# A change to a kernel

A Trainium2 kernel in raw Bass. Each change is traced through the code before it is run; then its result is given, and at the end why.

## The inputs

From the reference program:

~~~python
D_MODEL = 1024
BATCH = 1
SEQ = 512
DEPTH = 2
DEC_BATCH = 8
DEC_SEQ = 8
PAST_LEN = 4096
PAGE_SIZE = 128
CONV_WIDTH = 512
CONV_K = 3
RET_HEADS = 4
RET_DK = 128
RET_DV = 256
RET_QK_WIDTH = RET_HEADS * RET_DK
RET_V_WIDTH = RET_HEADS * RET_DV
RET_CHUNK = 128
MEM_LEN = 256
MEM_HEADS = 4
MEM_HEAD_DIM = 128
MEM_WIDTH = MEM_HEADS * MEM_HEAD_DIM
N_BRANCH = 3
D_FF = 4 * D_MODEL
ROPE_BASE = 10000.0
LN_EPS = 1e-5
GN_EPS = 1e-6
DEEPNORM_ALPHA = (2 * DEPTH) ** 0.25
DEEPNORM_BETA = (8 * DEPTH) ** -0.25
SPLITS = (CONV_WIDTH, CONV_WIDTH, CONV_WIDTH, RET_QK_WIDTH, RET_QK_WIDTH,
          RET_V_WIDTH, RET_V_WIDTH, MEM_WIDTH, N_BRANCH * D_MODEL)
IN_WIDTH = sum(SPLITS)
kernel_name = "hybrid_conv_retention_memory_deepnorm_step"
_drawn_inputs = setup_inputs
def setup_inputs(seed: int = 0) -> dict:
    key = jax.random.key(seed)
    ks = jax.random.split(key, 24)
    f32 = jnp.float32
    nrm = lambda k, shape, scale: jax.random.normal(k, shape, f32) * scale
    return {
        "x_prompt": nrm(ks[0], (BATCH, SEQ, D_MODEL), 1.0),
        "x_sample": nrm(ks[1], (DEC_BATCH, DEC_SEQ, D_MODEL), 1.0),
        "cache_mem_k": nrm(ks[2], (DEPTH, DEC_BATCH, MEM_LEN, MEM_HEADS, MEM_HEAD_DIM), 1.0),
        "cache_mem_v": nrm(ks[3], (DEPTH, DEC_BATCH, MEM_LEN, MEM_HEADS, MEM_HEAD_DIM), 1.0),
        "state_conv": nrm(ks[4], (DEPTH, DEC_BATCH, CONV_K - 1, CONV_WIDTH), 1.0),
        "state_ret": nrm(ks[5], (DEPTH, DEC_BATCH, RET_HEADS, RET_DK, RET_DV), RET_DK ** -0.5),
        "mem_prompt": nrm(ks[6], (BATCH, MEM_LEN, D_MODEL), 1.0),
        "w_in": nrm(ks[7], (DEPTH, D_MODEL, IN_WIDTH), D_MODEL ** -0.5),
        "b_gate": nrm(ks[8], (DEPTH, N_BRANCH * D_MODEL), 0.02),
        "conv_w": nrm(ks[9], (DEPTH, CONV_K, CONV_WIDTH), CONV_K ** -0.5),
        "ret_gn_g": 1.0 + nrm(ks[10], (DEPTH, RET_V_WIDTH), 0.02),
        "w_conv_out": nrm(ks[11], (DEPTH, CONV_WIDTH, D_MODEL), CONV_WIDTH ** -0.5),
        "w_ret_out": nrm(ks[12], (DEPTH, RET_V_WIDTH, D_MODEL), RET_V_WIDTH ** -0.5),
        "w_mem_out": nrm(ks[13], (DEPTH, MEM_WIDTH, D_MODEL), MEM_WIDTH ** -0.5),
        "w_out": nrm(ks[14], (DEPTH, D_MODEL, D_MODEL), DEEPNORM_BETA * D_MODEL ** -0.5),
        "w_mem_kv": nrm(ks[15], (DEPTH, D_MODEL, 2 * MEM_WIDTH), D_MODEL ** -0.5),
        "ln1_g": 1.0 + nrm(ks[16], (DEPTH, D_MODEL), 0.02),
        "ln1_b": nrm(ks[17], (DEPTH, D_MODEL), 0.02),
        "w_up": nrm(ks[18], (DEPTH, D_MODEL, D_FF), D_MODEL ** -0.5),
        "w_down": nrm(ks[19], (DEPTH, D_FF, D_MODEL), DEEPNORM_BETA * D_FF ** -0.5),
        "ln2_g": 1.0 + nrm(ks[20], (DEPTH, D_MODEL), 0.02),
        "ln2_b": nrm(ks[21], (DEPTH, D_MODEL), 0.02),
    }
def setup_inputs(seed=0):
    import zlib
    import numpy as np
    out = dict(_drawn_inputs(seed))
    spreads = {}
    factors = {'b_gate': 8.0, 'ret_gn_g': 8.0}
    for name, (base, spread) in spreads.items():
        noise = np.random.default_rng([zlib.crc32(name.encode()), seed]).standard_normal(out[name].shape)
        drawn = base * np.exp(spread * noise) if base else spread * noise
        out[name] = __import__('jax').numpy.asarray(drawn.astype(out[name].dtype))
    for name, factor in factors.items():
        out[name] = (out[name] * factor).astype(out[name].dtype)
    return out
~~~

## The kernel

This version passes the check below. Parts that the changes do not touch are left out, as marked.

~~~python
import numpy as np
import concourse.bass as bass
from concourse import mybir
F32 = mybir.dt.float32
F32R = mybir.dt.float32r
ALU = mybir.AluOpType
ACT = mybir.ActivationFunctionType
AX = mybir.AxisListType
DEPTH = 2
D = 1024
SEQ, NB, TS = 512, 8, 8
NS = NB * TS
N = NS + SEQ
HALF = N // 2
P = 128
KT = D // P
# ... lines 17 to 28 left out
T_RQK, T_RV, T_RG, T_RO, T_KV, T_MQ, T_CC, T_CH, T_CB = 0, 8, 16, 24, 40, 48, 52, 56, 60
T_AM, T_WO, T_FF, TILES = 64, 96, 104, 168
STATE_RING = 6
SEVEN = ((0, 0), (1, 0), (None, 1), (None, 2), (1, 1), (None, 3), (None, 4))
GRP = NB // 2
GT = GRP * TS
# ... lines 35 to 37 left out
RING = 4
PIECE = KT * P
# ... lines 40 to 74 left out
def layers(nc, xT, memT, kT_cache, v_cache, conv_state, ret_state, w_in, w_conv_out, w_ret_out,
# ... lines 76 to 78 left out
    def place(name, shape, dt, offset=None):
        size = 4 * int(np.prod(shape[1:]))
        if offset is None:
            offset, at[0] = at[0], at[0] + (size + 31) // 32 * 32
        return nc.alloc_sbuf_tensor_at(name, shape, dt, offset=offset)
    def here():
        return at[0]
    stage = place("stage", [P, 2, KT, 2 * P], F32)
    w_hi = place("w_hi", [P, RING, PIECE], F32R)
# ... lines 88 to 91 left out
    b_hi = place("b_hi", [P, KT, N], F32R)
# ... lines 93 to 108 left out
    a_g = here()
# ... lines 110 to 130 left out
    mq = c_at("mq", [P, H, N], F32, 0)
    cc = c_at("cc", [P, H, N], F32, 2304)
# ... lines 133 to 143 left out
    relu = c_at("relu", [P, 2, N], F32, 0)
    relu4 = c_at("relu4", [P, 4, HALF], F32, 0)
    y = c_at("y", [P, KT, N], F32, 2 * N)
    s_hi = c_at("s_hi", [P, 4, 4, HALF], F32R, 2 * N)
    s_lo = c_at("s_lo", [P, 4, 4, HALF], F32R, 2 * N + 16 * HALF)
    x_sums = c_at("x_sum", [P, 2, N], F32, 2 * N + 32 * HALF)
    q_hi = place("q_hi", [P, 4, 4, HALF], F32R, a_bhi)
    q_lo = place("q_lo", [P, 4, 4, HALF], F32R, a_blo)
    s_raw = place("s_raw", [P, 4, HALF], F32, a_g)
    part = place("part", [P, 4, HALF], F32, a_g + 4 * 4 * HALF)
    relu_odd = place("relu_odd", [P, 2, N], F32, a_g + 4 * 8 * HALF)
# ... lines 155 to 160 stand in the diff
    tmp = place("tmp", [P, 2, N], F32)
    hist = place("hist", [P, H, NB, 2], F32)
    tail = place("tail", [P, H, 2 * (NB + 1)], F32)
# ... lines 164 to 188 left out
    gp = nc.alloc_psum_tensor("gp", [P, 4, 512], F32)
    qb = nc.alloc_psum_tensor("qb", [P, 4, 512], F32)
    def pair(par):
        return gp[:, 2 * par:2 * par + 2, 0:HALF]
    COLS = (slice(0, HALF), slice(HALF, N))
    def halves(ap):
        return ap.rearrange("p (a b) -> p a b", a=2)
# ... lines 196 to 198 left out
    pair_free = [sem(f"pair_free{i}") for i in range(2)]
    stage_full = [sem(f"stage_full{i}") for i in range(2)]
    hi_done = sem("hi_done")
# ... lines 202 to 231 left out
    mq_ready = sem("mq_ready")
    cc_in = sem("cc_in")
# ... lines 234 to 237 left out
    b_ready = sem("b_ready")
# ... lines 239 to 243 left out
    d_ready, sq_ready, sq_added = sem("d_ready"), sem("sq_ready"), sem("sq_added")
    half_sq = [sem(f"half_sq{h}") for h in range(2)]
    half_sq_added = [sem(f"half_sq_added{h}") for h in range(2)]
    half_sum = [sem(f"half_sum{h}") for h in range(2)]
# ... lines 248 to 253 left out
    s_made, s_high, s_split = sem("s_made"), sem("s_high"), sem("s_split")
    b12_in, t_made, t_high, t_split = sem("b12_in"), sem("t_made"), sem("t_high"), sem("t_split")
    raw_high, raw_split = sem("raw_high"), sem("raw_split")
    prod_done, part_in, quarter_made = sem("prod_done"), sem("part_in"), sem("quarter_made")
    act_made, act_high = sem("act_made"), sem("act_high")
# ... lines 259 to 261 left out
        eng.wait_ge(side_full[bank], use(l, bank, tag))
    def drained(eng, l, bank, tag):
        eng.wait_ge(side_free[bank], use(l, bank, tag) + 1)
# ... lines 265 to 279 stand in the diff
        return stage[:, p % 2, 4 * k_half:4 * k_half + 4, column * P:(column + 1) * P]
    def pair_landed(eng, l, g, p):
        t = first_tile(g) + 2 * p
        eng.wait_ge(stage_full[p % 2], l * (TILES * 4) + (t - t % 4) * 4 + 16)
    def seven_free(eng, l, g, p, n):
        if p == 0:
            tile_is_done(eng, l, first_tile(g) - 4 + n // 2)
        else:
            eng.wait_ge(prod_done, 7 * pair_no(l, g, p - 1) + n + 1)
    def t_sum(i):
        return qb[:, i, :].rearrange("p (k c) -> p k c", k=4)
    def relu_of(p):
        return (relu, relu_odd)[p % 2]
# ... lines 293 to 295 left out
    def _(sp):
        def load(l, t, half, src):
            sp.wait_ge(split_done, l * TILES + t + 2)
            rows = src.shape[0] * src.shape[1] // P
            sp.dma_start(stage[:, half, 0:rows, :], src.rearrange("l (k p) c -> p (l k) c", p=P)).then_inc(stage_full[half], 16)
# ... lines 301 to 340 left out
        for h in range(2):
            for k in range(KT):
                sp.wait_ge(y_ready[h], k + 1)
                sp.dma_start(yT[k * P:(k + 1) * P, COLS[h]], y[:, k, COLS[h]]).then_inc(y_out, 16)
# ... lines 345 to 351 left out
    def _(pool):
        pool.sem_inc(split_done, RING)
        def split_four(l, first, rows=(KT, KT), high_made=False, behind=None):
            n = l * TILES + first
            for s in range(RING):
                if behind is None:
                    pool.wait_ge(tile_done, n + s + 1)
                else:
                    pool.wait_ge(prod_done, 7 * behind[1] + min(2 * s + 2, 7))
                    if s == 1 and behind[0]:
                        for i in (1, 0):
                            hidden_low(l, behind[0], 2, i)
                if s % 2 == 0 and not high_made:
                    pool.wait_ge(stage_full[s // 2], l * (TILES * 4) + first * 4 + 16)
                pool.sem_inc(split_begun, 1)
                nk = rows[s // 2]
                raw = stage[:, s // 2, 0:nk, (s % 2) * P:(s % 2 + 1) * P]
                hi, lo = (w[:, s, 0:nk * P].rearrange("p (k c) -> p k c", k=nk) for w in (w_hi, w_lo))
                if not high_made:
                    nc.gpsimd.tensor_scalar(hi, raw, 1.0, 1.0, ALU.mult, ALU.mult).then_inc(hi_done, 1)
                pool.wait_ge(hi_done, n + s + 1)
                for k in range(0, nk, 2):
                    ins = nc.gpsimd.tensor_tensor(lo[:, k:k + 2, :], raw[:, k:k + 2, :],
                                                  hi[:, k:k + 2, :].bitcast(F32), ALU.subtract)
                ins.then_inc(split_done, 1)
        def raw_low(l, g, p, i):
            n = (0, 1, 4)[i]
            q = pair_no(l, g, p)
            raw = quarter(p, *SEVEN[n])
            hi, lo = seven_slot(w_hi, n), seven_slot(w_lo, n)
            pool.wait_ge(raw_high, 3 * q + i + 1)
# ... lines 383 to 385 left out
            ins.then_inc(raw_split, 1)
        def hidden_low(l, g, p, i):
            pool.wait_ge(act_high, 2 * hidden_no(l, g, p) + 2 - i)
# ... lines 389 to 395 stand in the diff
                raw_low(l, g, p, 1)
                if g and p >= 2:
                    hidden_low(l, g, p - 2, 0)
                raw_low(l, g, p, 2)
                pool.wait_ge(raw_split, 3 * pair_no(l, g, p) + 3)
                pool.wait_ge(t_made, 4 * pair_no(l, g, p) + 4)
                pool.sem_inc(hi_done, 2)
                pool.sem_inc(split_done, 2)
        def layer(l, last):
            with pool.Fori(0, T_KV // RING - 1) as it:
# ... lines 406 to 424 stand in the diff
                hi, lo = (w[:, q // 4 * 2:q // 4 * 2 + 2, k * P:(k + 1) * P] for w in (w_hi, w_lo))
                ins = nc.gpsimd.tensor_tensor(lo, stage[:, q // 4, k, :].rearrange("p (s c) -> p s c", s=2),
                                              hi.bitcast(F32), ALU.subtract)
            ins.then_inc(first_split, 1)
            if q % 4 == 3:
                pool.wait_ge(first_split, q + 1)
                pool.sem_inc(stage_full[q // 4], 16)
                pool.sem_inc(hi_done, 2)
                pool.sem_inc(split_done, 2)
# ... lines 434 to 440 left out
    def _(pe):
        mm = nc.tensor.matmul
        pe.sem_inc(tile_done, RING)
        def product(l, t, half_t, i, hi, lo, nk=KT, wait_k=None, within=None):
            pe.wait_ge(split_done, l * TILES + t + 1 + RING)
            pe.wait_ge(pair_free[i % 2], l * (TILES // 2) + half_t + 1)
            n, last = 0, None
            for k in range(nk):
                if wait_k is not None:
                    wait_k(k)
                for w, x in ((w_hi, hi), (w_hi, lo), (w_lo, hi)):
                    for half in range(2):
                        last = mm(gp[:, 2 * (i % 2) + half, 0:HALF], w[:, i % 4, k * P:(k + 1) * P],
                                  x(k, half), start=(n == 0), stop=(n == 3 * nk - 1))
                    n += 1
                if within is not None and k == nk // 2 - 1:
                    within()
            last.then_inc(tile_done, 1)
        def half_product(l, t, part):
            i = t % 2
            if part == 0:
                pe.wait_ge(split_done, l * TILES + t + 1 + RING)
                pe.wait_ge(pair_free[i], l * (TILES // 2) + t // 2 + 1)
# ... lines 464 to 480 left out
        def four_a(l, t, ks_between):
# ... lines 482 to 502 left out
            for j in (2, 3):
                may_start_a(l, t, j)
                half_rows(j, 0, *X, range(KT)).then_inc(half_done, 1)
        def four_b(l, t, bank_free):
# ... lines 507 to 514 left out
            for j in (2, 3):
                pe.wait_ge(bank_free, l * 4 + j + 1)
                half_rows(j, 1, *X, range(KT)).then_inc(tile_done, 1)
# ... lines 518 to 536 left out
        X = (tiles_of(x_hi), tiles_of(x_lo))
# ... lines 538 to 543 left out
        def average(bank, rows, start=True, stop=True):
            last = f32(qb[:, bank, 0:HALF], per_d, rows, start=start, stop=stop)
            if stop:
                last.then_inc(side_full[bank], 1)
        def norm_shift(l, x):
            pe.wait_ge(shift_sum, l * 2 + x + 1)
            for h in range(2):
                take(l, h, ("shift", x))
# ... lines 552 to 570 stand in the diff
            return f32(out, in_, ident[0:p, 0:p])
        for l in range(DEPTH):
            four_a(l, T_RQK, ks_between=lambda: norm_stats(l - 1, 1, 1) if l else None)
            four_b(l, T_RQK, rot_a)
            for i in range(4, 8):
                product(l, T_RQK + i, (T_RQK + i) // 2, i, *X)
            pe.wait_ge(short_in, l + 1)
            with pe.Fori(0, 2) as j:
                for i in (0, 2):
                    pe.wait_ge(split_done, l * TILES + j * 4 + T_RV + i + 2 + RING)
                    for t in (1, 2, 3, 4, 0):
                        first = 0 if t == 0 else NS + (t - 1) * P
                        if t == 1:
                            pe.wait_ge(pair_free[0], l * (TILES // 2) + j * 2 + (T_RV + i) // 2 + 1)
                        elif t == 0:
                            pe.wait_ge(pair_free[1], l * (TILES // 2) + j * 2 + (T_RV + i) // 2 + 1)
# ... lines 587 to 606 left out
            def scores(c):
                cols = slice(NS + c * P, NS + (c + 1) * P)
# ... lines 609 to 750 left out
            for i in range(4):
                t = T_KV + i
                pe.wait_ge(split_done, l * TILES + t + 1 + RING)
                pe.wait_ge(pair_free[i % 2], l * (TILES // 2) + t // 2 + 1)
# ... lines 755 to 761 left out
            for i in (0, 2):
                t = T_KV + 4 + i
                pe.wait_ge(split_done, l * TILES + t + 2 + RING)
                pe.wait_ge(pair_free[i // 2], l * (TILES // 2) + (T_KV + 4) // 2 + 1)
# ... lines 766 to 773 left out
            def seven_products(g, p):
# ... lines 775 to 780 left out
                def one(n, bank, rows, start):
                    hi, lo = rows
                    for k in range(4):
                        for m, (w, x) in enumerate(((w_hi, hi), (w_hi, lo), (w_lo, hi))):
                            last = mm(gp[:, bank, 0:HALF], seven_slot(w, n)[:, k, :], x[k], start=(start and k == m == 0),
                                      stop=(k == 3 and m == 2), **({} if start else {"skip_group_check": True}))
                    last.then_inc(prod_done, 1)
                pe.wait_ge(raw_split, 3 * q + 1)
                pe.wait_ge(pair_free[0], l * (TILES // 2) + half_t + 1)
                one(0, a, rows_of(0, 0), True)
# ... lines 791 to 797 stand in the diff
                pe.wait_ge(t_split, 4 * q + 2)
                pe.wait_ge(part_in, 4 * q + 1)
                one(3, a, rows_sum(1), False)
                pe.wait_ge(raw_split, 3 * q + 3)
                pe.wait_ge(part_in, 4 * q + 2)
                one(4, c, rows_sum(3), False)
                pe.wait_ge(t_split, 4 * q + 3)
                pe.wait_ge(part_in, 4 * q + 3)
                one(5, a, rows_sum(2), False)
                pe.wait_ge(t_split, 4 * q + 4)
# ... lines 808 to 814 stand in the diff
                    product(l, j * 4 + T_MQ + i, j * 2 + (T_MQ + i) // 2, i, *X)
            Z = (tiles_of(b_hi, 0), tiles_of(b_lo, 0))
            Y = (tiles_of(b_hi, 4), tiles_of(b_lo, 4))
            def gate_of(n, within=None):
                t = T_AM + 4 * (n // 2) + n % 2
                product(l, t, t // 2, n % 2, *X, within=within)
            def out_of(n):
                t = T_AM + 4 * (n // 2) + 2 + n % 2
                product(l, t, t // 2, 2 + n % 2, *(Y if n >= KT else Z), nk=4)
            pe.wait_ge(mq_ready, l * 4 + 4)
# ... lines 825 to 957 left out
    def _(act):
        act_fn = nc.scalar.activation
        for p in range(KT // 2):
            rows = slice(2 * p * P, (2 * p + 2) * P)
            act.dma_start(r[:, 2 * p:2 * p + 2, COLS[0]],
                          xT[rows, COLS[0]].rearrange("(k p) c -> p k c", p=P)).then_inc(x_in[0][p], 16)
        for q in range(KT):
            act.wait_ge(first_in[q], 16)
            hi = w_hi[:, q // 4 * 2:q // 4 * 2 + 2, q % 4 * 2 * P:(q % 4 + 1) * 2 * P]
            act_fn(hi.rearrange("p s (k c) -> p k s c", k=2),
                   stage[:, q // 4, q % 4 * 2:q % 4 * 2 + 2, :].rearrange("p k (s c) -> p k s c", s=2),
                   ACT.Copy).then_inc(first_hi, 1)
        def free_pair(ins, i):
            ins.then_inc(pair_free[i % 2], 1)
        def gate_tile(l, t, i, br, tile):
            tile_is_done(act, l, t)
# ... lines 974 to 979 stand in the diff
                return act_fn(dst[64:P, 1], src(slice(0, 64)), ACT.Copy)
            def rot_first_half(l, j):
                act.wait_ge(half_done, l * 16 + j + 1)
                act.wait_ge(rot_done, l * 8 + 2)
                turn(l, j, lambda p: gp[p, j, 0:HALF], rot4[:, j]).then_inc(rot_a, 1)
# ... lines 985 to 989 left out
            act_fn(x_short[:, :, NS:2 * NS], x_lo[:, :, 0:NS].bitcast(F32), ACT.Copy).then_inc(short_in, 1)
# ... lines 991 to 993 left out
            for j in range(4):
                tile_is_done(act, l, T_RQK + j)
                act.wait_ge(rot_a_done, l * 4 + j + 1)
                turn(l, j, lambda p: gp[p, j, 0:HALF], rot4[:, j]).then_inc(rot_in, 1)
                act.wait_ge(rot_in, l * 8 + j + 1)
                act.sem_inc(pair_free[j // 2], 1)
            for i in range(4, 8):
# ... lines 1001 to 1006 left out
                act.sem_inc(pair_free[i % 2], 1)
# ... lines 1008 to 1013 left out
            for i in range(4):
                cols = slice(i * 2 * P, (i + 1) * 2 * P)
                act.wait_ge(values_done, l * 4 + i + 1)
                act_fn(v[:, 1:5, cols], gp[:, 0:2, :].rearrange("p a (b c) -> p (a b) c", b=2), ACT.Copy).then_inc(v_ready, 1)
                act.wait_ge(v_ready, l * 4 + i + 1)
                act.sem_inc(pair_free[0], 1)
                tile_is_done(act, l, T_RV + 2 * i + 1)
                act_fn(v_low[:, cols], gp[NS:P, 2, 0:2 * P], ACT.Copy).then_inc(v_low_in, 1)
            def sigmoid(i):
                tile_is_done(act, l, T_RG + i)
                if i >= 2:
                    act.wait_ge(pair_free[i % 2], l * (TILES // 2) + (T_RG + i - 2) // 2 + 2)
# ... lines 1026 to 1081 left out
            act.dma_start(mt_raw[:, :, :], memT.rearrange("(k p) m -> p k m", p=P)).then_inc(mem_in, 16)
            for i in range(STATE_RING):
                act.wait_ge(s_out_done[i], (l + 1) * 16 * state_loads(i))
            for i in range(4):
# ... lines 1086 to 1154 stand in the diff
                tile_is_done(act, l, T_KV + i)
                act_fn(km[:, i, :], gp[:, 2 * (i % 2), 0:ML], ACT.Copy).then_inc(km_ready, 1)
# ... lines 1157 to 1175 stand in the diff
                          tail[:, :, :].rearrange("p a b -> p (a b)")).then_inc(tail_out, 16)
            def cache_in(i):
                src = (kT_cache[bass.ds(l, 1), i, :, :].rearrange("l p c -> (l p) c") if i < NB else
# ... lines 1179 to 1190 left out
            def conv_gate(n):
                t = T_AM + 4 * (n // 2) + n % 2
                if n >= 4:
                    act.wait_ge(pair_free[n % 2], l * (TILES // 2) + (t - 8 + 2) // 2 + 2)
# ... lines 1195 to 1205 left out
            def transposed(h):
                b0 = 2 * (h % 2)
                for m in range(2):
# ... lines 1209 to 1211 left out
                    act_fn(pT[:, m, :], qb[:, b0 + m, :], ACT.Copy).then_inc(side_free[b0 + m], 1)
# ... lines 1213 to 1241 left out
            act_fn(ov[:, :], qb[:, 1, 0:2 * P], ACT.Copy).then_inc(side_free[1], 1)
# ... lines 1243 to 1246 left out
            for m in range(KT):
                if m == 0:
                    act.wait_ge(m_ready, l * 8 + 8)
                act_fn(r[:, m, :], x_hi[:, m, :].bitcast(F32), ACT.Copy, scale=ALPHA).then_inc(scaled_in, 1)
            def norm(x, start_next):
# ... lines 1252 to 1256 left out
                act_fn(halves(shift[:, :]), qb[:, 0:2, 0:HALF], ACT.Copy, scale=KT / SHIFT_TILES).then_inc(shift_in, 1)
                act.wait_ge(shift_in, n + 1)
                for bank in (0, 1):
                    act.sem_inc(side_free[bank], 1)
                for k in range(4):
                    act.wait_ge(d_ready, n * 4 + k + 1)
                    if k >= 2:
                        act.wait_ge(sq_added, n * 3 + 1)
                    act_fn(sq[:, k % 2, :], r[:, k, :], ACT.Square).then_inc(sq_ready, 1)
                def square(h, k):
                    if h == 0:
                        act.wait_ge(added_a, n * 4 + k - 4 + 1)
                    else:
                        act.wait_ge(pair_free[(k - 4) // 2],
# ... lines 1271 to 1279 stand in the diff
                def root_of(h):
                    act.wait_ge(lvar_in, n * 2 + h + 1)
                    act_fn(var[:, COLS[h]], var[:, COLS[h]], ACT.Sqrt).then_inc(lstd_in, 1)
                def high(h, k):
                    act.wait_ge(y1_ready[h], n * 8 + k + 1)
                    if last:
                        act_fn(y[:, k, COLS[h]], r[:, k, COLS[h]], ACT.Identity, bias=vcol(b + k)).then_inc(y_ready[h], 1)
                    else:
                        act_fn(x_hi[:, k, COLS[h]], r[:, k, COLS[h]], ACT.Identity, bias=vcol(b + k)).then_inc(xh_in[h], 1)
                for k in range(4, 7):
                    square(0, k)
                act_fn(warm[:, :], per_d[:, 0:1], ACT.Sqrt)
# ... lines 1292 to 1305 stand in the diff
                if last:
                    act_fn(racc[:, COLS[1]], qb[:, 1, 0:HALF], ACT.Copy).then_inc(last_mean_in, 1)
                root_of(1)
# ... lines 1309 to 1321 left out
            def relu_first_half(j):
                act.wait_ge(half_done, l * 16 + 8 + j + 1)
                act.wait_ge(hid_ready, l * 32 + 2)
                act_fn(relu4[:, j, :], gp[:, j, 0:HALF], ACT.Relu).then_inc(relu_a, 1)
            act_fn(lb1_scaled[:, :], vec[:, V_LB1:V_LB1 + KT], ACT.Copy, scale=ALPHA).then_inc(lb1_in, 1)
# ... lines 1327 to 1333 left out
            def relu_tile(g, i):
                tile_is_done(act, l, g * 16 + T_FF + i)
                act.wait_ge(hid_ready, l * 32 + i + 1)
                act_fn(halves(relu[:, i % 2, :]), pair(i % 2), ACT.Relu).then_inc(relu_in, 1)
                act.wait_ge(relu_in, l * 8 + i + 1)
                act.sem_inc(pair_free[i % 2], 1)
            for j in range(4):
                tile_is_done(act, l, T_FF + j)
                act.wait_ge(hidden_a, l * 4 + j + 1)
                act_fn(relu4[:, j, :], gp[:, j, 0:HALF], ACT.Relu).then_inc(relu_in, 1)
                act.wait_ge(relu_in, l * 8 + j + 1)
                act.sem_inc(pair_free[j // 2], 1)
# ... lines 1346 to 1364 left out
    def _(dve):
# ... lines 1366 to 1388 left out
        for l in range(DEPTH):
# ... lines 1390 to 1406 left out
            for i in range(4):
                cols = slice(i * 2 * P, (i + 1) * 2 * P)
# ... lines 1409 to 1434 left out
            def decays(c):
                cols = slice(NS + c * P, NS + (c + 1) * P)
# ... lines 1437 to 1458 left out
            def masked_queries():
                link(vec_.memset(q_of[:, :, :, :], 0.0))
                for b in range(NB):
                    cols, own = slice(b * TS, (b + 1) * TS), slice(b % GRP * TS, (b % GRP + 1) * TS)
# ... lines 1463 to 1539 left out
            for g in range(2):
                cols = slice(g * GT, (g + 1) * GT)
# ... lines 1542 to 1556 left out
            def row_sums(g, k):
# ... lines 1558 to 1566 left out
                vec_.tensor_tensor(s_raw[:, 3, :], a12, s_raw[:, 1, :], ALU.subtract).then_inc(s_made, 1)
            def row_sums_low(g, k):
                hi, lo = sums_of(g)
                dve.wait_ge(s_high, l * 8 + 4 * g + k + 1)
                vec_.tensor_tensor(lo[:, :, k, :], s_raw[:, :, :], hi[:, :, k, :].bitcast(F32),
                                   ALU.subtract).then_inc(s_split, 1)
                dve.wait_ge(s_split, l * 8 + 4 * g + k + 1)
            def weight_sum(g, p, i):
                q = pair_no(l, g, p)
                minus = vec_.tensor_tensor
                if i == 1:
                    pair_landed(dve, l, g, p)
                    dve.wait_ge(b12_in, q + 1)
                    ins = minus(t_sum(0), t_sum(2), quarter(p, 0, 0), ALU.subtract)
                elif i == 2:
                    ins = minus(t_sum(1), quarter(p, 1, 1), t_sum(0), ALU.subtract)
                elif i == 3:
                    ins = minus(t_sum(2), quarter(p, 1, 1), t_sum(2), ALU.subtract)
                else:
                    ins = minus(t_sum(3), quarter(p, 1, 0), t_sum(1), ALU.subtract)
                ins.then_inc(t_made, 1)
                dve.wait_ge(t_made, 4 * q + i)
            def sum_low(g, p, i):
                q, n = pair_no(l, g, p), (2, 3, 5, 6)[i - 1]
                dve.wait_ge(t_high, 4 * q + i)
                vec_.tensor_tensor(seven_slot(w_lo, n), t_sum(i - 1), seven_slot(w_hi, n).bitcast(F32),
                                   ALU.subtract).then_inc(t_split, 1)
            def quarter_out(g, p, which):
# ... lines 1595 to 1600 left out
                dve.wait_ge(prod_done, 7 * q + n)
                dve.wait_ge(part_in, 4 * q + parts)
                vec_.tensor_tensor(t[:, column, COLS[half]], part[:, i, :], gp[:, bank, 0:HALF],
                                   ALU.add).then_inc(quarter_made, 1)
                dve.wait_ge(quarter_made, 4 * q + which + 1)
# ... lines 1606 to 1613 stand in the diff
                    if more:
                        sum_low(g, p + 1, 1)
                        weight_sum(g, p + 1, 2)
                        weight_sum(g, p + 1, 3)
                        sum_low(g, p + 1, 2)
                        weight_sum(g, p + 1, 4)
                    quarter_out(g, p, 1)
                    quarter_out(g, p, 2)
                    done(p, 1)
                    if more:
                        sum_low(g, p + 1, 3)
                    quarter_out(g, p, 3)
# ... lines 1626 to 1646 stand in the diff
                us = u[:, 0:NB * (TS + 2)].rearrange("p (b t) -> p b t", b=NB)
                upr = u[:, NB * (TS + 2):PAD]
                tile_is_done(dve, l, T_CH + i)
                dve.wait_ge(cc_in, l * 4 + i + 1)
# ... lines 1651 to 1653 left out
                c3 = cc[:, i, :]
                link(vec_.tensor_tensor(us[:, :, 2:TS + 2], gp[:, b0, 0:NS].rearrange("p (b t) -> p b t", b=NB),
# ... lines 1656 to 1659 left out
                dve.wait_ge(pair_free[i % 2], l * (TILES // 2) + (T_CH + i) // 2 + 2)
# ... lines 1661 to 1671 left out
            for i in range(4):
                tile_is_done(dve, l, T_CB + i)
                vec_.tensor_tensor(halves(cc[:, i, :]), pair(i % 2), halves(cc[:, i, :]), ALU.mult).then_inc(pair_free[i % 2], 1)
                dve.wait_ge(pair_free[i % 2], l * (TILES // 2) + (T_CB + i) // 2 + 2)
                split(b_hi[:, i, :], b_lo[:, i, :], cc[:, i, :]).then_inc(z_ready, 1)
# ... lines 1677 to 1753 left out
            def norm(x, ahead):
# ... lines 1755 to 1783 left out
                def half_sums(h, k):
                    ins = add_sum(k, COLS[h])
                    if k == KT - 2:
                        ins.then_inc(half_sum[h], 1)
                    else:
                        link(ins)
                def half_square(h, k):
                    dve.wait_ge(half_sq[h], n * 4 + k - 4 + 1)
                    vec_.tensor_tensor(sqacc[:, COLS[h]], sqacc[:, COLS[h]], sq[:, k % 2, COLS[h]],
                                       ALU.add).then_inc(half_sq_added[h], 1)
                    dve.wait_ge(half_sq_added[h], n * 3 + k - 4 + 1)
# ... lines 1795 to 1819 left out
                def finished(h):
                    low(h, KT - 1)
                    dve.wait_ge(y1_ready[h], n * 8 + 8)
                    for bank in (h, 2 + h):
                        dve.sem_inc(side_free[bank], 1)
# ... lines 1825 to 1841 left out
                dve.sem_inc(d_ready, 1)
# ... lines 1843 to 1847 left out
                dve.sem_inc(d_ready, 1)
# ... lines 1849 to 1854 left out
                half_sums(0, 4)
                add_half(0, 5)
                half_sums(0, 5)
                half_square(0, 4)
                add_half(0, 6)
                half_sums(0, 6)
                half_square(0, 5)
                half_square(0, 6)
# ... lines 1863 to 1881 stand in the diff
                    normal(0, 4)
                    normal(0, 5)
                    variance(1)
# ... lines 1885 to 1909 left out
            def hidden(i, t, cols):
                link(vec_.tensor_tensor(t, t, t, ALU.mult))
                link(vec_.tensor_copy(b_hi[:, i, cols], t))
                return vec_.tensor_tensor(b_lo[:, i, cols], t, b_hi[:, i, cols].bitcast(F32), ALU.subtract)
            def down(g, m):
                tile_is_done(dve, l, g * 16 + T_FF + 8 + m)
                vec_.tensor_tensor(halves(r[:, m, :]), halves(r[:, m, :]), pair(m % 2),
                                   ALU.add).then_inc(pair_free[m % 2], 1)
            def squared(p, i):
# ... lines 1919 to 1925 stand in the diff
                    vec_.tensor_tensor(b_lo[:, 6 + i, :], relu_odd[:, i, :], b_hi[:, 6 + i, :].bitcast(F32),
                                       ALU.subtract).then_inc(hid_ready, 1)
            for j in range(4):
                dve.wait_ge(relu_a, l * 4 + j + 1)
                hidden(j, relu4[:, j, :], COLS[0]).then_inc(hidden_a, 1)
            for j in range(4):
                dve.wait_ge(relu_in, l * 8 + j + 1)
                hidden(j, relu4[:, j, :], COLS[1]).then_inc(hid_ready, 1)
            for i in range(4, 8):
                dve.wait_ge(relu_in, l * 8 + i + 1)
                hidden(i, relu[:, i % 2, :], slice(0, N)).then_inc(hid_ready, 1)
# ... lines 1937 to 2024 left out
~~~

## The check

Each version is built for the chip and then run in the instruction-level simulator with its race detector on. The run must end, and the outputs must be finite and agree with the reference within bounds. A version can fail by a data race, a semaphore race, a deadlock, NaN or inf, wrong values, a read of memory that it has not written, or a refusal by the build. The simulator fills memory that was never written with NaN and refuses most reads of bytes that still belong to an earlier tile. The race detector takes semaphore waits and drains, with what follows from them, as order. Queue order serves between TensorE's matmuls and transposes, except in the row-tile case below; on another engine it does not order a compute instruction's write after an earlier compute instruction's read, whatever the distance. It also counts as data races, when nothing orders them, two engines on one PSUM bank and 32-partition quadrant, reads included; two matmuls from different row tiles of one tiling mode into one bank and quadrant; and two Pool instructions in which different Q7 cores both read or both write the same 16 partitions, the cores being counted from each operand's start partition. A wait on an engine's compute instruction covers its earlier compute instructions. Most reads of SBUF or PSUM bytes last written under another tensor's name are refused, padding included.

## Change 1, to the kernel above

~~~diff
--- before.py
+++ after.py
@@ -155,6 +155,7 @@
     shift = c_at("shift", [P, N], F32, 9728)
     racc, dacc, sqacc, var = (place(n, [P, N], F32, a_g + 4 * N * i)
                               for i, n in enumerate(("racc", "dacc", "sqacc", "var")))
+    sq_more = place("sq_more", [P, HALF], F32, a_g + 16 * N)
     sq = place("sq", [P, 2, N], F32, a_g + 20 * N)
     table_sb = place("table_sb", [P, K_ALL], F32)
     vec = place("vec", [P, V_ALL], F32)
@@ -265,15 +266,21 @@
     def tile_is_done(eng, l, t):
         eng.wait_ge(tile_done, l * TILES + t + 1 + RING)
     def pair_no(l, g, p):
-        return (l * 4 + g) * 4 + p
+        return l * 14 + (4 * g - 2 if g else 0) + p
     def hidden_no(l, g, p):
         return (l * 3 + g - 1) * 4 + p
+    def pairs(g):
+        return 4 if g else 2
     def first_tile(g):
-        return T_FF + 16 * g if g else T_MQ
+        return T_FF + 16 * g if g else T_CC
     def sums_of(g):
         return (s_hi, s_lo) if g else (q_hi, q_lo)
     def out_of_pair(g, p):
-        return (relu, relu_odd)[p % 2] if g else (mq, cc)[p // 2][:, 2 * (p % 2):2 * (p % 2) + 2, :]
+        return (relu, relu_odd)[p % 2] if g else cc[:, 2 * p:2 * p + 2, :]
+    def square_of(h, k):
+        if h == 1 and k >= 6:
+            return var[:, COLS[1]] if k == 6 else sq_more[:, :]
+        return sq[:, k % 2, COLS[h]]
     def seven_slot(w, n):
         return w[:, n // 2, n % 2 * 4 * P:(n % 2 + 1) * 4 * P].rearrange("p (k c) -> p k c", k=4)
     def quarter(p, k_half, column):
@@ -389,7 +396,7 @@
             nc.gpsimd.tensor_tensor(b_lo[:, 2 * p + i, :], relu_of(p)[:, i, :], b_hi[:, 2 * p + i, :].bitcast(F32),
                                     ALU.subtract).then_inc(hid_ready, 1)
         def seven_splits(l, g):
-            for p in range(4):
+            for p in range(pairs(g)):
                 raw_low(l, g, p, 0)
                 if g and p >= 2:
                     hidden_low(l, g, p - 2, 1)
@@ -406,19 +413,23 @@
                 split_four(l, it * RING + RING)
             with pool.Fori(0, 2) as it:
                 split_four(l, it * RING + T_KV, high_made=True)
+            split_four(l, T_MQ)
             seven_splits(l, 0)
-            split_four(l, T_CH, behind=(0, pair_no(l, 0, 3)))
+            split_four(l, T_CH, behind=(0, pair_no(l, 0, 1)))
             split_four(l, T_CB)
             with pool.Fori(0, (T_WO - T_AM) // RING) as it:
                 split_four(l, it * RING + T_AM, rows=(KT, KT // 2))
-            with pool.Fori(0, (T_FF + 16 - T_WO) // RING) as it:
-                split_four(l, it * RING + T_WO)
+            split_four(l, T_WO)
+            split_four(l, T_WO + 4)
+            split_four(l, T_FF, high_made=True)
+            with pool.Fori(1, 4) as it:
+                split_four(l, it * RING + T_FF)
             for g in range(1, 4):
                 seven_splits(l, g)
                 split_four(l, T_FF + 16 * g + 8, behind=(g, pair_no(l, g, 3)))
                 split_four(l, T_FF + 16 * g + 12)
             if not last:
-                split_four(l, TILES)
+                split_four(l, TILES, high_made=True)
         for q in range(KT):
             pool.wait_ge(first_hi, q + 1)
             for k in (q % 4 * 2, q % 4 * 2 + 1):
@@ -552,19 +563,28 @@
                 average(h, racc[:, COLS[h]])
         def norm_stats(l, x, h):
             n, cols = l * 2 + x, COLS[h]
-            pe.wait_ge(half_sum[h], n + 1)
+            if h == 0:
+                pe.wait_ge(half_sum[h], n + 1)
+            else:
+                pe.wait_ge(sq_added, n * 3 + 3)
             take(l, h, ("mean", x))
             average(h, dacc[:, cols], stop=False)
-            pe.wait_ge(half_sq_added[h], n * 3 + 3)
+            if h == 0:
+                pe.wait_ge(half_sq_added[h], n * 3 + 3)
             take(l, 2 + h, ("sq", x))
             average(2 + h, sqacc[:, cols], stop=False)
             if h == 0:
                 pe.wait_ge(added_a, n * 4 + 4)
             else:
+                for k in range(4, KT - 1):
+                    pe.wait_ge(pair_free[(k - 4) // 2], l * (TILES // 2) + (T_WO + 4, TILES - 4)[x] // 2 + 1 + k % 2 + 1)
+                    average(h, r[:, k, cols], start=False, stop=False)
+                    pe.wait_ge(half_sq[h], n * 4 + k - 4 + 1)
+                    average(2 + h, square_of(h, k), start=False, stop=False)
                 pe.wait_ge(pair_free[1], l * (TILES // 2) + (T_FF, TILES)[x] // 2 + 1)
             average(h, r[:, KT - 1, cols], start=False)
             pe.wait_ge(half_sq[h], n * 4 + 4)
-            average(2 + h, sq[:, (KT - 1) % 2, cols], start=False)
+            average(2 + h, square_of(h, KT - 1), start=False)
         def transpose(out, in_, p=P):
             return nc.tensor.transpose(out, in_, ident[0:p, 0:p])
         def flip(out, in_, p=P):
@@ -791,7 +811,7 @@
                 pe.wait_ge(raw_split, 3 * q + 2)
                 pe.wait_ge(pair_free[1], l * (TILES // 2) + half_t + 1)
                 one(1, b, rows_of(1, 0), True)
-                if p == 0 and g < 2:
+                if g < 2 and p == 0:
                     pe.wait_ge(s_split, l * 8 + 4 * g + 4)
                 pe.wait_ge(t_split, 4 * q + 1)
                 one(2, c, rows_sum(0), True)
@@ -808,7 +828,9 @@
                 pe.wait_ge(quarter_made, 4 * q + 1)
                 one(6, b, rows_of(1, 1), True)
                 pe.sem_inc(tile_done, 2)
-            for p in range(4):
+            for i in range(4):
+                product(l, T_MQ + i, (T_MQ + i) // 2, i, *X)
+            for p in range(2):
                 seven_products(0, p)
             with pe.Fori(2, 4) as j:
                 for i in range(4):
@@ -974,6 +996,69 @@
             ins = act_fn(halves(gate[:, i, :]), pair(i % 2), ACT.Sigmoid, bias=vcol(V_BG + br * KT + tile))
             free_pair(ins, i)
         for l in range(DEPTH):
+            def sums_high(g, k):
+                act.wait_ge(s_made, l * 8 + 4 * g + k + 1)
+                if k:
+                    act.wait_ge(s_split, l * 8 + 4 * g + k)
+                act_fn(sums_of(g)[0][:, :, k, :], s_raw[:, :, :], ACT.Copy).then_inc(s_high, 1)
+            def raw_to_bank(g, p):
+                q = pair_no(l, g, p)
+                pair_landed(act, l, g, p)
+                if q:
+                    act.wait_ge(t_split, 4 * q - 1)
+                act_fn(t_sum(2), quarter(p, 0, 1), ACT.Copy).then_inc(b12_in, 1)
+            def seven_high(g, p, n):
+                q = pair_no(l, g, p)
+                seven_free(act, l, g, p, n)
+                k_half, i = SEVEN[n]
+                if k_half is not None:
+                    act_fn(seven_slot(w_hi, n), quarter(p, k_half, i), ACT.Copy).then_inc(raw_high, 1)
+                else:
+                    act.wait_ge(t_made, 4 * q + i)
+                    act_fn(seven_slot(w_hi, n), t_sum((0, 1, 2, 3)[i - 1]), ACT.Copy).then_inc(t_high, 1)
+            def keep_part(q, n, bank, i):
+                act.wait_ge(prod_done, 7 * q + n + 1)
+                if q:
+                    act.wait_ge(quarter_made, 4 * (q - 1) + 4)
+                act_fn(part[:, i, :], gp[:, bank, 0:HALF], ACT.Copy).then_inc(part_in, 1)
+            def hidden_high(g, p, i):
+                act.wait_ge(act_made, 2 * hidden_no(l, g, p) + 2 - i)
+                act_fn(b_hi[:, 2 * p + i, :], relu_of(p)[:, i, :], ACT.Copy).then_inc(act_high, 1)
+            def seven_aside(g):
+                for p in range(pairs(g)):
+                    q, a, more = pair_no(l, g, p), (0, 3)[p % 2], p < pairs(g) - 1
+                    if more:
+                        raw_to_bank(g, p + 1)
+                    keep_part(q, 0, a, 0)
+                    if more:
+                        seven_high(g, p + 1, 0)
+                    if g and p:
+                        hidden_high(g, p - 1, 0)
+                    if more:
+                        seven_high(g, p + 1, 1)
+                    keep_part(q, 2, 1, 1)
+                    if more:
+                        seven_high(g, p + 1, 2)
+                    keep_part(q, 3, a, 2)
+                    if more:
+                        seven_high(g, p + 1, 3)
+                        seven_high(g, p + 1, 4)
+                    keep_part(q, 5, a, 3)
+                    if more:
+                        seven_high(g, p + 1, 5)
+                    if g:
+                        hidden_high(g, p, 1)
+                    if more:
+                        seven_high(g, p + 1, 6)
+            def weights_high(t):
+                s = t % RING
+                tile_is_done(act, l, t - RING)
+                if s == 0:
+                    act.wait_ge(hi_done, l * TILES + t)
+                if s % 2 == 0:
+                    act.wait_ge(stage_full[s // 2], l * (TILES * 4) + (t - s) * 4 + 16)
+                act_fn(w_hi[:, s, :].rearrange("p (k c) -> p k c", k=KT),
+                       stage[:, s // 2, :, (s % 2) * P:(s % 2 + 1) * P], ACT.Copy).then_inc(hi_done, 1)
             def turn(l, j, src, dst):
                 act_fn(dst[:, 0], src(slice(0, P)), ACT.Copy)
                 act_fn(dst[0:64, 1], src(slice(64, P)), ACT.Copy)
@@ -1086,69 +1171,6 @@
                 if i == 0:
                     act.wait_ge(pair_free[1], l * (TILES // 2) + (T_RO + 7) // 2 + 2)
                 gate_tile(l, T_RO + 8 + i, i, 1, 4 + i)
-            def sums_high(g, k):
-                act.wait_ge(s_made, l * 8 + 4 * g + k + 1)
-                if k:
-                    act.wait_ge(s_split, l * 8 + 4 * g + k)
-                act_fn(sums_of(g)[0][:, :, k, :], s_raw[:, :, :], ACT.Copy).then_inc(s_high, 1)
-            def raw_to_bank(g, p):
-                q = pair_no(l, g, p)
-                pair_landed(act, l, g, p)
-                if q:
-                    act.wait_ge(t_split, 4 * q - 1)
-                act_fn(t_sum(2), quarter(p, 0, 1), ACT.Copy).then_inc(b12_in, 1)
-            def seven_high(g, p, n):
-                q = pair_no(l, g, p)
-                seven_free(act, l, g, p, n)
-                k_half, i = SEVEN[n]
-                if k_half is not None:
-                    act_fn(seven_slot(w_hi, n), quarter(p, k_half, i), ACT.Copy).then_inc(raw_high, 1)
-                else:
-                    act.wait_ge(t_made, 4 * q + i)
-                    act_fn(seven_slot(w_hi, n), t_sum((0, 1, 2, 3)[i - 1]), ACT.Copy).then_inc(t_high, 1)
-            def keep_part(q, n, bank, i):
-                act.wait_ge(prod_done, 7 * q + n + 1)
-                if q:
-                    act.wait_ge(quarter_made, 4 * (q - 1) + 4)
-                act_fn(part[:, i, :], gp[:, bank, 0:HALF], ACT.Copy).then_inc(part_in, 1)
-            def hidden_high(g, p, i):
-                act.wait_ge(act_made, 2 * hidden_no(l, g, p) + 2 - i)
-                act_fn(b_hi[:, 2 * p + i, :], relu_of(p)[:, i, :], ACT.Copy).then_inc(act_high, 1)
-            def seven_aside(g):
-                for p in range(4):
-                    q, a, more = pair_no(l, g, p), (0, 3)[p % 2], p < 3
-                    if more:
-                        raw_to_bank(g, p + 1)
-                    keep_part(q, 0, a, 0)
-                    if more:
-                        seven_high(g, p + 1, 0)
-                    if g and p:
-                        hidden_high(g, p - 1, 0)
-                    if more:
-                        seven_high(g, p + 1, 1)
-                    keep_part(q, 2, 1, 1)
-                    if more:
-                        seven_high(g, p + 1, 2)
-                    keep_part(q, 3, a, 2)
-                    if more:
-                        seven_high(g, p + 1, 3)
-                        seven_high(g, p + 1, 4)
-                    keep_part(q, 5, a, 3)
-                    if more:
-                        seven_high(g, p + 1, 5)
-                    if g:
-                        hidden_high(g, p, 1)
-                    if more:
-                        seven_high(g, p + 1, 6)
-            def weights_high(t):
-                s = t % RING
-                tile_is_done(act, l, t - RING)
-                if s == 0:
-                    act.wait_ge(hi_done, l * TILES + t)
-                if s % 2 == 0:
-                    act.wait_ge(stage_full[s // 2], l * (TILES * 4) + (t - s) * 4 + 16)
-                act_fn(w_hi[:, s, :].rearrange("p (k c) -> p k c", k=KT),
-                       stage[:, s // 2, :, (s % 2) * P:(s % 2 + 1) * P], ACT.Copy).then_inc(hi_done, 1)
             for i in range(4):
                 weights_high(T_KV + i)
             for i in range(4):
@@ -1157,19 +1179,25 @@
                 act.wait_ge(km_ready, l * 8 + i + 1)
                 act.sem_inc(pair_free[i % 2], 1)
                 weights_high(T_KV + 4 + i)
-                sums_high(0, i)
-            act.wait_ge(b_ready, l * 9 + 9)
-            raw_to_bank(0, 0)
             for i in (0, 2):
                 tile_is_done(act, l, T_KV + 5 + i)
                 for m in range(2):
                     act_fn(vm[:, m, i * P:(i + 2) * P], gp[:, i + m, 0:2 * P], ACT.Copy).then_inc(km_ready, 1)
                     act.wait_ge(km_ready, l * 8 + 4 + i + m + 1)
                     act.sem_inc(pair_free[i // 2], 1)
-                for n in ((0, 1, 2, 3) if i == 0 else (4, 5, 6)):
-                    seven_high(0, 0, n)
             act.dma_start(kT_new[bass.ds(l, 1), :, :, :].rearrange("l p h m -> (l p) h m"), km[:, :, :]).then_inc(km_out, 16)
             act.dma_start(v_new[bass.ds(l, 1), :, :].rearrange("l (m p) c -> p (l m) c", p=P), vm[:, :, :]).then_inc(km_out, 16)
+            for i in range(4):
+                sums_high(0, i)
+                tile_is_done(act, l, T_MQ + i)
+                act_fn(halves(mq[:, i, :]), pair(i % 2), ACT.Copy).then_inc(mq_ready, 1)
+                act.wait_ge(mq_ready, l * 4 + i + 1)
+                act.sem_inc(pair_free[i % 2], 1)
+                if i == 0:
+                    act.wait_ge(b_ready, l * 9 + 9)
+                    raw_to_bank(0, 0)
+                for n in ((0, 1), (2,), (3, 4, 5), (6,))[i]:
+                    seven_high(0, 0, n)
             seven_aside(0)
             act.wait_ge(z_ready, l * 4 + 4)
             act.dma_start(conv_new[bass.ds(l, 1), :, :].rearrange("l p c -> (l p) c"),
@@ -1271,9 +1299,9 @@
                                     l * (TILES // 2) + (T_WO + 4, TILES - 4)[x] // 2 + 1 + k % 2 + 1)
                     if k < 6:
                         act.wait_ge(sq_added, n * 3 + k - 2)
-                    else:
+                    elif h == 0:
                         act.wait_ge(half_sq_added[h], n * 3 + k - 5)
-                    act_fn(sq[:, k % 2, COLS[h]], r[:, k, COLS[h]], ACT.Square).then_inc(half_sq[h], 1)
+                    act_fn(square_of(h, k), r[:, k, COLS[h]], ACT.Square).then_inc(half_sq[h], 1)
                 def mean_square(h):
                     filled(act, l, h, ("mean", x))
                     act_fn(shift[:, COLS[h]], qb[:, h, 0:HALF], ACT.Square).then_inc(mean_sq_in, 1)
@@ -1292,14 +1320,21 @@
                 square(0, 7)
                 mean_square(0)
                 root_of(0)
+                def ahead(j):
+                    if not last:
+                        weights_high((T_FF, TILES)[x] + j)
                 square(1, 4)
+                ahead(0)
                 high(0, 0)
                 square(1, 5)
+                ahead(1)
                 high(0, 1)
                 square(1, 6)
+                ahead(2)
                 high(0, 2)
                 high(0, 3)
                 square(1, 7)
+                ahead(3)
                 for k in range(4, 6 if last else KT):
                     high(0, k)
                 mean_square(1)
@@ -1606,8 +1641,8 @@
                 if which % 2:
                     dve.sem_inc(pair_free[which // 2], 1)
             def seven_aside(g, done):
-                for p in range(4):
-                    more = p < 3
+                for p in range(pairs(g)):
+                    more = p < pairs(g) - 1
                     if more:
                         weight_sum(g, p + 1, 1)
                     quarter_out(g, p, 0)
@@ -1626,21 +1661,24 @@
                     done(p, 0)
                     if more:
                         sum_low(g, p + 1, 4)
-            def queries_or_gates(p, i):
+            def gates_out(p, i):
                 if i == 0:
-                    dve.sem_inc((mq_ready, cc_in)[p // 2], 2)
+                    dve.sem_inc(cc_in, 2)
             for k in range(4):
                 row_sums(0, k)
                 row_sums_low(0, k)
-            weight_sum(0, 0, 1)
-            sum_low(0, 0, 1)
-            weight_sum(0, 0, 2)
-            weight_sum(0, 0, 3)
-            sum_low(0, 0, 2)
-            weight_sum(0, 0, 4)
+                if k == 1:
+                    weight_sum(0, 0, 1)
+                elif k == 2:
+                    sum_low(0, 0, 1)
+                    weight_sum(0, 0, 2)
+                    weight_sum(0, 0, 3)
+                elif k == 3:
+                    sum_low(0, 0, 2)
+                    weight_sum(0, 0, 4)
             sum_low(0, 0, 3)
             sum_low(0, 0, 4)
-            seven_aside(0, queries_or_gates)
+            seven_aside(0, gates_out)
             dve.wait_ge(hist_in, l * 16 + 16)
             for i in range(4):
                 u = up[:, i % 2, :]
@@ -1863,19 +1901,13 @@
                 add_half(0, 7)
                 variance(0)
                 add_half(1, 4)
-                half_sums(1, 4)
                 inverse(0)
                 centre(0, 0)
                 normal(0, 0)
                 add_half(1, 5)
-                half_square(1, 4)
-                half_sums(1, 5)
                 normal(0, 1)
                 add_half(1, 6)
-                half_square(1, 5)
-                half_sums(1, 6)
                 normal(0, 2)
-                half_square(1, 6)
                 normal(0, 3)
                 add_half(1, 7)
                 if last:
@@ -1919,7 +1951,7 @@
                 t = relu_of(p)[:, i, :]
                 vec_.scalar_tensor_tensor(t, t, 0.0, t, ALU.max, ALU.mult).then_inc(act_made, 1)
             def up_projection(g):
-                seven_aside(g, lambda p, i: squared(p, i))
+                seven_aside(g, squared)
                 dve.wait_ge(hid_ready, l * 32 + g * 8 + 6 + 2)
                 for i in (1, 0):
                     dve.wait_ge(act_high, 2 * hidden_no(l, g, 3) + 2 - i)
~~~

### Trace

1. Hunks, in order.
- New SBUF name `sq_more` at `a_g + 16*N`, HALF wide. `pair_no` becomes 14 per layer, `pairs(g)` is 2 or 4, `first_tile(0)` is T_CC=52, `out_of_pair(0,p)` is cc only, and `square_of` is new.
- Pool: `seven_splits` runs over `pairs(g)`. `split_four(l, T_MQ)` is added, `behind` names pair 1, and T_FF and TILES are `high_made`.
- PE: `norm_stats` for h=1 waits `sq_added` and averages r and the squares of tiles 4..6 directly. T_MQ uses `product`, then two seven-pairs follow.
- ACT: helpers move up unchanged except for `pairs(g)`. The MQ copies, `sums_high` and `seven_high` are interleaved. Squares use `square_of`. `ahead(j)` makes four w_hi slots.
- DVE: weight sums are interleaved with row sums, `gates_out` raises only cc_in, and `half_sums(1,*)` and `half_square(1,*)` go.

2. Pair numbering. g=0 gives 0,1; g=1 gives 2..5; g=2 gives 6..9; g=3 gives 10..13; layer 1 starts at 14. There are no gaps, so prod_done (7 per pair), raw_split (3) and t_made (4) stay consecutive. At l=1, `raw_to_bank(0,0)` has q=14 and waits t_split 55, the third split of pair 13.

3. Tile and stage counts. Tiles 48..51 take four single increments of split_done and hi_done. Tiles 52..55 take two pairs of `sem_inc(...,2)`. `pair_landed` for p=0 wants stage_full[0] = 52*4+16 = 224, and for p=1 (t=54, t-t%4=52) stage_full[1] = 224. The load of tile 52 waits split_done 54, so tiles 48 and 49 are split (4+50). Those Pool instructions come after Pool's own stage reads. `quarter` and `split_four` address the same stage layout.

4. Does Pool overwrite a weight slot in use for T_MQ? `pool.wait_ge(tile_done, n + s + 1)` with s=0 means tile 44 is done, counting the four initial increments. PE queue order covers its earlier reads.

5. pair_free across MQ. After tile 47 each parity has 24 releases. The products ask for 25, 25, 26, 26, which is the same one-ahead offset as every other product. ACT releases after waiting mq_ready. CC pair 0 then asks for 27 if `half_t` is 26; its defining line is left out. DVE releases one of each parity per pair, in `if which % 2`.

6. Do ACT and DVE block each other around the first seven? ACT i=0: sums 0, MQ0, b12_in, n=0,1. DVE: row 0 (s_high 1), row 1 (s_high 2), then weight sum 1. ACT i=1 runs `sums_high(0,1)` before n=2, so s_high 2 comes before t_made 1 is needed. DVE then does row 2 (s_high 3, ACT i=2), sum_low 1 (t_high 1, already made) and sums 2 and 3. ACT n=3 and n=5 need t_made 2 and 3, both available. ACT i=3 needs s_made 4, from row 3, which follows weight sum 3. n=6 needs t_made 4, after sum_low 2 on t_high 2. No cycle.

7. Slots in that interleaving. `seven_free` at p=0 waits tile 48+n//2: n=0,1 on 48, n=2,3 on 49, n=4,5 on 50, n=6 on 51. MQ i has been awaited where those n are issued (n=3 at i=2 needs only 49). Pool's read of the old w_hi slot is ordered through split_done, PE and tile_done. DVE's w_lo writes follow t_high, which follows the same wait.

8. qb banks. ACT writes bank 2 after b_ready; DVE reads it after b12_in and writes bank 0. ACT reads bank 0 after t_made 1, DVE reads it after t_high 1, and only then does weight sum 2 touch banks 0 and 1. Weight sum 4 reads bank 1 after sum_low 2, so after ACT's n=3 read. Bank 2 goes to ACT at n=5, after t_made 3. Bank 3 goes to ACT after t_made 4. No overlap.

9. mq is now written by ACT, before its b_ready wait. Do older users of those c bytes remain? `sums_high(0,0)` waited s_made, a DVE instruction behind all DVE retention work, and tile_done 48 covers PE. The layout of the other c tensors is left out. A DVE reader of mq without mq_ready is also covered: `sum_low(0,0,4)` waits t_high from ACT's n=6, issued after ACT waited mq_ready 4. PE waits `mq_ready, l*4+4`, and exactly four arrive.

10. Norm, second half: are removed sums replaced? dacc and sqacc hold tiles 0..3. PE adds r[:,4..6] and their squares, then r[:,7] and its square. Eight terms reach each of banks 1 and 3, one start and one stop per bank. Tile 4 waits pair_free[0] ≥ 52, tile 5 ≥ 53, tile 6 pair_free[1] ≥ 52 and tile 7 ≥ 53 (x=0, l=0). ACT uses the same formula for its squares.

11. Removed `half_sum[1]`: does `sq_added` 3 imply dacc is complete for tile 3? It would if DVE adds r[3] to dacc before the third square add. Those lines are left out; no printed line shows the reverse.

12. Square buffers. Tiles 4 and 5 use sq slots 0 and 1 after sq_added 2 and 3. Tile 6 uses var's second columns, tile 7 sq_more, so no h=1 square reuses a slot and dropping half_sq_added[1] is sound. `variance(1)` needs the stopped bank groups, and PE's queue puts the var read before them. `variance(0)` and `root_of(0)` use COLS[0]. sq_more spans bytes 9216..10368 from a_g, between var's end at 9216 and sq at 11520. It overlaps relu_odd, whose use ended before the first down product was complete: hid_ready leads to PE, then to pair_free, which ACT waits. ACT writes both buffers under the names PE reads. They are SBUF F32, legal moving operands.

13. `ahead(j)`. For T_FF: tile 100+j was needed by `add_half(1,4+j)`, whose release `square(1,4+j)` awaited. hi_done 104 and the T_FF loads depend on tiles up to 103 only. Pool then waits hi_done 105..108 and inherits stage_full through ACT. TILES works alike: 168 highs, stage_full (l+1)*672+16. The final norm skips it, and Pool skips the split under `not last`.

14. Does PE hang inside `four_a` of T_FF on h=1 statistics? ACT reaches square(1,7) through highs 0..3, which need `normal(0,0..3)`. Those need the h=0 statistics, supplied before. DVE's `add_half(1,7)` needs tile 103, issued before. No dependency returns to PE's waiting point.

15. PSUM between MQ and the sevens: PE writes gp pairs under pair_free, and DVE first reads gp in quarter_out after prod_done and part_in, following ACT's copy. Pool's `T_CH` split waits prod_done 7*1+2 for slot 0, when pair 1's products 0 and 1 are complete.

16. Weighing. No fault is established. The riskiest new access is PE's early read of the second half of dacc behind sq_added, whose deciding order is unprinted. Next is tile 6's square in var, closed by `average(2 + h, square_of(h, k), ...)` preceding the stop that variance awaits. The sums, counts and ordering agree, so a pass is forecast.

Verdict before the run: it passes the check (chance of passing: 80 in 100).

### Result

The version passed the check.

## Why change 1 passed

A near version deadlocked:

~~~text
DeadlockException: Deadlock detected!
simulate(): machine quiescent with 33 timeline(s) still parked — deadlock:
  core 0 I-18830: parked on SemWait { wait: SyncWait { sync_type: semaphore, id: 217, ant_name: Some("t_made"), wait_mode: sem_ge_imm, wait_value: Some(2), wait_reg: None }, receive_overhead_ns: 8 }
  core 0 I-204: parked on SemWait { wait: SyncWait { sync_type: semaphore, id: 100, ant_name: Some("split_done"), wait_mode: sem_ge_imm, wait_value: Some(58), wait_reg: None }, receive_overhead_ns: 0 }
[cut]
~~~

From that version to this one:

~~~diff
--- before.py
+++ after.py
@@ -1197,5 +1197,5 @@
                     act.wait_ge(b_ready, l * 9 + 9)
                     raw_to_bank(0, 0)
-                for n in ((0, 1), (2, 3), (4, 5), (6,))[i]:
+                for n in ((0, 1), (2,), (3, 4, 5), (6,))[i]:
                     seven_high(0, 0, n)
             seven_aside(0)
~~~

The place most easily broken is the new interleaving of ACT and DVE at `for n in ((0, 1), (2,), (3, 4, 5), (6,))[i]:`. `seven_high(0, 0, 3)` has `SEVEN[3]` = (None, 2), so it waits `t_made` 2 (q=0). That increment is `weight_sum(0, 0, 2)`. DVE issues it only in the `k == 2` arm, after `row_sums_low(0, 2)`, which waits `s_high` 3. ACT raises `s_high` to 3 in `sums_high(0, 2)`, the first line of its trip i=2.

In the near version the tuple `(2, 3)` put n=3 in trip i=1. ACT then waited for `t_made` 2 before it could issue the `sums_high` that DVE needed to reach it: a two-engine cycle. The message shows that wait: `t_made`, wait_value 2. The wait for `split_done` 58 is likely `load` for tile 56 (56 + 2), a consequence.

In this version n=3 and n=5 (`t_made` 2 and 3) follow `sums_high(0, 2)`, and n=6 (`t_made` 4) follows `sums_high(0, 3)`. n=2 stays in trip 1, so `t_high` 1 is there for `sum_low(0, 0, 1)`. The rule comes from the code: each engine stops at its own wait, so an increment must not depend on a later instruction of the waiting engine.

On a chip. No chip run of this version is shown, and a pass in the simulator leaves that open.

The trace in hindsight. The forecast was right. Step 6 decided it: it ran both queues trip by trip, placed n=3 after `sums_high(0, 2)` and found no cycle. Step 11 stayed open, since the DVE lines that order the last dacc add before `sq_added` 3 are left out; the race-free pass supports that order in the simulator only. Step 5 (`half_t` of the sevens) and step 9 (layout of the other c tensors) also touched left-out lines, and the pass shows no fault there. Step 16 ranked the early dacc read as the riskiest access, whereas the near run puts the narrowest margin at n=3.

To carry over. When two in-order engines feed each other through semaphores and their work is interleaved anew, check for each wait that its increment needs nothing the waiting engine issues later; moving one item a trip earlier can close a cycle.
